# A change to a kernel

A Trainium2 kernel in raw Bass. Each change is traced through the code before it is run; then its result is given, and at the end why.

## The inputs

From the reference program:

~~~python
D_MODEL = 1024
BATCH = 1
SEQ = 256
DEPTH = 2
CHUNK = 64
Q_BLOCK = 128
SPARSE_Q_BLOCK = 64
D_MIX = D_MODEL
D_A = D_MIX // 2
D_B = D_MIX - D_A
HEAD_DIM = 64
A_HEADS = D_A // HEAD_DIM
B_HEADS = D_B // (2 * HEAD_DIM)
B_VDIM = 2 * HEAD_DIM
IDX_HEADS = 4
IDX_DIM = 64
TOPK_MAX = 256
ROPE_THETA = 500000.0
ROT_DIM = HEAD_DIM // 4
EPS = 1e-6
D_PLE = 256
NEG_INF = -1e30
D_IN = 3 * D_A + IDX_HEADS * IDX_DIM + IDX_DIM + IDX_HEADS + D_A + 4 * D_B
kernel_name = "hybrid_dsa_diffattn_sandwich_ple"
_drawn_inputs = setup_inputs
def setup_inputs(seed: int = 0) -> dict:
    key = jax.random.key(seed)
    ks = jax.random.split(key, 14)
    f32 = jnp.float32
    def nrm(k, shape, scale):
        return jax.random.normal(k, shape, f32) * scale
    return {
        "x": nrm(ks[0], (BATCH, SEQ, D_MODEL), 1.0),
        "p": nrm(ks[1], (DEPTH, BATCH, SEQ, D_PLE), 1.0),
        "pre_norm_g": 1.0 + nrm(ks[2], (DEPTH, D_MODEL), 0.02),
        "w_in": nrm(ks[3], (DEPTH, D_MODEL, D_IN), D_MODEL ** -0.5),
        "w_out": nrm(ks[4], (DEPTH, D_MIX, D_MODEL), D_MIX ** -0.5),
        "post_norm_g": 1.0 + nrm(ks[5], (DEPTH, D_MODEL), 0.02),
        "lambda_q1": nrm(ks[6], (DEPTH, HEAD_DIM), 0.1),
        "lambda_k1": nrm(ks[7], (DEPTH, HEAD_DIM), 0.1),
        "lambda_q2": nrm(ks[8], (DEPTH, HEAD_DIM), 0.1),
        "lambda_k2": nrm(ks[9], (DEPTH, HEAD_DIM), 0.1),
        "subln_g": 1.0 + nrm(ks[10], (DEPTH, B_VDIM), 0.02),
        "w_ple_gate": nrm(ks[11], (DEPTH, D_MODEL, D_MODEL), D_MODEL ** -0.5),
        "w_ple_proj": nrm(ks[12], (DEPTH, D_PLE, D_MODEL), D_PLE ** -0.5),
        "ple_norm_g": 1.0 + nrm(ks[13], (DEPTH, D_MODEL), 0.02),
    }
def setup_inputs(seed=0):
    import zlib
    import numpy as np
    out = dict(_drawn_inputs(seed))
    spreads = {}
    factors = {}
    for name, (base, spread) in spreads.items():
        noise = np.random.default_rng([zlib.crc32(name.encode()), seed]).standard_normal(out[name].shape)
        drawn = base * np.exp(spread * noise) if base else spread * noise
        out[name] = __import__('jax').numpy.asarray(drawn.astype(out[name].dtype))
    for name, factor in factors.items():
        out[name] = (out[name] * factor).astype(out[name].dtype)
    return out
~~~

## The kernel

This version passes the check below. Parts that the changes do not touch are left out, as marked.

~~~python
import math
from contextlib import ExitStack
import concourse.bass as bass
from concourse import mybir
DEPTH, SEQ, D_MODEL, D_PLE = 2, 256, 1024, 256
P = 128
NB = SEQ // P
KT = D_MODEL // P
HEAD = 64
CHUNK = 64
TOPK = min(256, SEQ // 4)
D_HALF = D_MODEL // 2
A_HEADS, B_HEADS, IDX_HEADS = 8, 4, 4
ROT = HEAD // 4
EPS = 1e-6
NEG = -1e30
INADMISSIBLE = -1e38
TAKEN = -3e38
IDX_W = IDX_HEADS * HEAD + HEAD + IDX_HEADS
N = 512
_sizes = [D_HALF, D_HALF, D_HALF, IDX_HEADS * HEAD, HEAD, IDX_HEADS, D_HALF, D_HALF, D_HALF, D_HALF, D_HALF]
_off = [sum(_sizes[:i]) for i in range(len(_sizes))]
COL = dict(QA=_off[0], KA=_off[1], VA=_off[2], IDX=_off[3], GA=_off[6], QB=_off[7], KB=_off[8], VB=_off[9],
           GB=_off[10])
KU = 2
IN_CHUNKS = ["IDX", "QB", "KB", "VB", "QA", "KA", "VA", "GA", "GB"]
UNITS = [("PLE", n, 0, KU, N) for n in range(2)]
for _c in IN_CHUNKS:
    UNITS += [(_c, 0, k, KU, IDX_W if _c == "IDX" else N) for k in range(0, KT, KU)]
for _c in ("WO", "WG"):
    UNITS += [(_c, n, k, KU, N) for n in range(2) for k in range(0, KT, KU)]
U = len(UNITS)
FIRST = {}
for _i, _u in enumerate(UNITS):
    FIRST.setdefault(_u[0], _i)
LAST_OF = {(_u[0], _u[1]): _i for _i, _u in enumerate(UNITS)}
UQ = KT // KU
B0_ORDER = [("PLE", 0), ("PLE", 1)] + [(c, 0) for c in IN_CHUNKS] + [("WO", 0), ("WO", 1), ("WG", 0), ("WG", 1)]
RAW_SLOTS, SLOTS = 5, 11
START = [1, 2, 5, 6, 7, 11, 12, 13, 15, 17, 19]
UE = KU * N
def layer_steps(L):
    out = []
    def mms(chunk, order, side):
        for i, (u, b) in enumerate(order):
            out.append(("mm", FIRST[chunk] + u, b))
            out.extend(side.get(i, ()))
    both = [(u, b) for u in range(UQ) for b in range(NB)]
    one = lambda b, n=UQ: [(u, b) for u in range(n)]
    ple = [(n, b) for n in range(2) for b in range(NB)]
    t8 = lambda src, b: [("t8", src, b, 0), ("t8", src, b, 1)]
    if L == 0:
        out += [("pT", 0), ("pre", 0, 0)]
        mms("PLE", ple, {0: [("pre", 1, 0)], 2: t8("h", 0), 3: t8("h", 1)})
        mms("IDX", both, {})
        mms("QB", both, {3: [("TI", 0)], 5: [("D", 0)], 6: [("D", 1)]})
    else:
        mms("PLE", ple, {0: [("ple0", 1, 1, L - 1)] + t8("h", 0), 2: [("ple1", 1, L - 1)]})
        mms("IDX", one(0), {0: [("pre", 1, L)]})
        mms("QB", one(0), {1: t8("h", 1)})
        mms("IDX", one(1), {})
        mms("QB", one(1), {1: [("TI", 0)], 2: [("D", 0)], 3: [("D", 1)]})
    mid = [[] for _ in range(6 * len(both))]
    placed = [(0, ("TI", 1)), (1, ("T", "QB", 0)), (2, ("D", 2)), (3, ("D", 3)), (4, ("T", "QB", 1)), (5, ("lam",)),
              (10, ("T", "KB", 0)), (12, ("T", "KB", 1)), (26, ("T", "QA", 0)), (28, ("T", "QA", 1)),
              (34, ("T", "KA", 0)), (36, ("T", "KA", 1))]
    placed += [(i, ("S", n)) for n, i in enumerate([11, 13, 15, 17, 19, 21, 35, 36, 37, 38, 40, 42])]
    placed += [(i, ("E", n)) for n, i in enumerate([11, 13, 15, 17, 19, 21, 35, 36, 37, 38, 40, 42])]
    placed += [(i, ("R", n)) for n, i in enumerate([12, 14, 16, 18, 20, 22, 37, 38, 39, 40, 42, 44])]
    placed += [(i, ("PT", n)) for n, i in enumerate([17, 21, 25, 37, 38, 40, 41, 42, 44])]
    placed += [(i, ("PV", n)) for n, i in enumerate([18, 23, 26, 40, 41, 42, 43, 44, 46])]
    placed += [(19, ("hv", 0)), (21, ("hn", 0)), (27, ("hv", 1)), (29, ("hn", 1))]
    placed += [(i, ("topk", 0, r)) for r, i in enumerate([1, 2, 3, 4, 5, 6, 7, 8])]
    placed += [(i, ("topk", 1, r)) for r, i in enumerate([9, 24, 25, 26, 27, 29, 31, 32])]
    rank = {"PV": 1, "PT": 2, "T": 3, "TI": 3, "D": 3, "S": 4, "E": 4.5, "hv": 5, "hn": 6, "R": 7, "topk": 8, "lam": 9}
    for i, step in sorted(placed, key=lambda q: (q[0], rank[q[1][0]], q[1][1:])):
        mid[i].append(step)
    for c, chunk in enumerate(["KB", "VB", "QA", "KA", "VA", "GA"]):
        mms(chunk, both, dict(enumerate(mid[c * len(both):(c + 1) * len(both)])))
    mms("GB", one(0), {})
    mms("GB", one(1), {2: t8("y", 0)})
    mms("WO", one(0, 2 * UQ), {4: t8("y", 1) + [("post0", 0, 0)]})
    mms("WO", one(1, 2 * UQ), {0: [("post0", 0, 1)], 1: [("post1", 0)], 4: [("post0", 1, 0)],
                               5: t8("x", 0) + ([("pT", L + 1)] if L + 1 < DEPTH else [])})
    mms("WG", one(0, 2 * UQ), {0: [("post0", 1, 1)], 1: [("post1", 1)], 4: [("ple0", 0, 0, L)], 5: t8("x", 1)})
    mms("WG", one(1, 2 * UQ), {0: [("ple0", 0, 1, L)], 1: [("ple1", 0, L)],
                               3: [("pre", 0, L + 1)] if L + 1 < DEPTH else [], 4: [("ple0", 1, 0, L)]})
    if L + 1 == DEPTH:
        out += [("ple0", 1, 1, L), ("ple1", 1, L)]
    return out
def all_steps():
    steps = [(L, s) for L in range(DEPTH) for s in layer_steps(L)]
    last_use = {}
    for pos, (L, s) in enumerate(steps):
        if s[0] == "mm":
            last_use[L * U + s[1]] = pos
    high, low = [[] for _ in steps], [[] for _ in steps]
    at = 0
    for g in range(DEPTH * U):
        at = max(at, START[g] if g < SLOTS else last_use[g - SLOTS] + 1)
        high[at].append(g)
        low[at + (g >= SLOTS)].append(g)
    return steps, high, low
def build(nc, x, p, pre_norm_g, w_in, w_out, post_norm_g, lambda_q1, lambda_k1, lambda_q2, lambda_k2, subln_g,
          w_ple_gate, w_ple_proj, ple_norm_g, rope, out):
    fp32, f32r, bf16 = mybir.dt.float32, mybir.dt.float32r, mybir.dt.bfloat16
    ALU, ACT, AX = mybir.AluOpType, mybir.ActivationFunctionType, mybir.AxisListType
    STEPS, HIGH, LOW = all_steps()
    ctx = ExitStack()
    with ctx:
        def sb(name, shape, dt=fp32):
            return ctx.enter_context(nc.sbuf_tensor(name, shape, dt))
        def sem(name):
            return ctx.enter_context(nc.semaphore(name))
        raw = sb("raw", [P, RAW_SLOTS, UE])
        w_hi = sb("w_hi", [P, SLOTS, UE], f32r)
        w_lo = sb("w_lo", [P, SLOTS, UE], f32r)
        resid = sb("resid", [P, NB, D_MODEL])
        work = sb("work", [P, NB, D_MODEL])
        act_hi = sb("act_hi", [P, NB, KT, P], f32r)
        act_lo = sb("act_lo", [P, NB, KT, P], f32r)
        p_raw = sb("p_raw", [P, NB, D_PLE])
        p_hi = sb("p_hi", [P, NB, D_PLE // P, P], f32r)
        p_lo = sb("p_lo", [P, NB, D_PLE // P, P], f32r)
        emb = sb("emb", [P, NB, D_MODEL])
        v_all = sb("v_all", [P, NB, 2, D_HALF])
        z_idx = v_all[:, :, 0, 0:6 * HEAD]
        gate = sb("gate", [P, NB, D_HALF])
        qT = [sb("qT_b", [P, 4, SEQ]), sb("qT_a", [P, 4, SEQ])]
        kT = sb("kT", [P, 4, SEQ])
        y_mix = [[qT[g][:, :, b * P:(b + 1) * P] for b in range(NB)] for g in range(2)]
        probs = sb("probs", [P, 4, N])
        pT = sb("pT", [P, 3, 4, P])
        idxT = pT[:, 0:2, :, :].rearrange("p a t q -> p (a t q)")[:, 0:3 * SEQ].rearrange("p (j t) -> p j t", j=3)
        score = [sb("score0", [P, P]), sb("score1", [P, SEQ])]
        sel_mask = [sb("sel_mask0", [P, P], bf16), sb("sel_mask1", [P, SEQ], bf16)]
        causal = sb("causal", [P, CHUNK], bf16)
        ident = sb("ident", [P, P])
        ident16 = sb("ident16", [P, P], bf16)
        g_norm = sb("g_norm", [P, D_MODEL])
        g_ple = sb("g_ple", [P, D_MODEL])
        g_sub = sb("g_sub", [P, P])
        lam_in = sb("lam_in", [P, 4, HEAD])
        lam_s = sb("lam_s", [P, 2])
        lam_e = sb("lam_e", [P, 2])
        neg_lam = sb("neg_lam", [P, 1])
        rot_tab = sb("rot_tab", [P, NB, 2 * ROT])
# ... lines 148 to 158 left out
        rstd = sb("rstd", [P, 3, NB])
# ... lines 160 to 163 left out
        minus_half = sb("minus_half", [P, B_HEADS])
        proj = [ctx.enter_context(nc.psum_tensor(f"proj{i}", [P, N], fp32)) for i in range(4)]
        sc = [ctx.enter_context(nc.psum_tensor(f"sc{i}", [P, N], fp32)) for i in range(2)]
        tr = ctx.enter_context(nc.psum_tensor("tr", [P, N], fp32))
        pv = ctx.enter_context(nc.psum_tensor("pv", [P, N], fp32))
# ... lines 169 to 171 left out
        b0_done = sem("b0_done")
# ... lines 173 to 175 left out
        rope_in, gpost_in, gple_in, small_in = (sem(n) for n in ("rope_in", "gpost_in", "gple_in", "small_in"))
        const_done = sem("const_done")
        sq_done = [sem(f"sq_done{i}") for i in range(3)]
        var_done = [sem(f"var_done{i}") for i in range(3)]
        rstd_done = [sem(f"rstd_done{i}") for i in range(3)]
        h_done, x1_done, x2_done = sem("h_done"), sem("x1_done"), sem("x2_done")
# ... lines 182 to 194 left out
        wo_scaled, wg_sig, e_done = sem("wo_scaled"), sem("wg_sig"), sem("e_done")
        lam_sum, lam_exp, lam_done = sem("lam_sum"), sem("lam_exp"), sem("lam_done")
        dve_chain, pool_chain = sem("dve_chain"), sem("pool_chain")
        stored = sem("stored")
        def bank_of(chunk, n, b):
            if chunk == "PLE":
                return 2 * (1 - n) + b
            if chunk in ("WO", "WG"):
                return (2 if b == 0 else 0) + n
            return 2 * (IN_CHUNKS.index(chunk) % 2) + b
        def wait_sum(eng, L, chunk, n, b):
            if b == 0:
                eng.wait_ge(b0_done, L * len(B0_ORDER) + B0_ORDER.index((chunk, n)) + 1)
            else:
                eng.wait_ge(unit_used, L * U + LAST_OF[chunk, n] + 1)
        Z_ORDER = ["QB", "KB", "QA", "KA"]
        def z_view(chunk, b):
            half = Z_ORDER.index(chunk) % 2
            return work[:, b, half * N:(half + 1) * N]
        tr_steps = [s for s in layer_steps(0) if s[0] in ("TI", "T", "PT")]
        TRN = len(tr_steps)
        def tr_index(L, s):
            return L * TRN + tr_steps.index(s) + 1
        def s_task(i):
            g, r = divmod(i, 6)
            if r < 2:
                return g, 0, list(range(r, 8, 2)), P
            q, odd = divmod(r - 2, 2)
            return g, 1, [4 * q + odd, 4 * q + odd + 2], SEQ
        def pt_task(n):
            si = [0, 2, 4, 6, 7, 8, 9, 10, 11][n]
            g, b, maps, keys = s_task(si)
            return g, b, [(m // 2 if g == 0 else m, kt, si, j * keys + kt * P)
                          for j, m in enumerate(maps) for kt in range(b + 1)]
        PT_OF_S = {}
# ... lines 230 to 232 left out
        PV_GROUP = [(0, 0, [0]), (0, 1, [1, 2]), (1, 0, [3, 4]), (1, 1, [5, 6, 7, 8])]
        T8_BASE = dict(h=0, y=4, x=8)
        def t8_index(kind, b, half):
            return T8_BASE[kind] + 2 * b + half
        block = ctx.enter_context(nc.Block())
        @block.sync
        def _(sp):
            sp.dma_start(p_raw[:, :, :], p[0, 0].rearrange("(b p) d -> p b d", p=P)).then_inc(p_in[0], 16)
            for g in range(DEPTH * U):
                L, u = divmod(g, U)
                chunk, n, k0, nk, cols = UNITS[u]
                if chunk == "PLE":
                    src = w_ple_proj[L, :, n * N:(n + 1) * N]
                elif chunk == "WO":
                    src = w_out[L, k0 * P:(k0 + nk) * P, n * N:(n + 1) * N]
                elif chunk == "WG":
                    src = w_ple_gate[L, k0 * P:(k0 + nk) * P, n * N:(n + 1) * N]
                else:
                    src = w_in[L, k0 * P:(k0 + nk) * P, COL[chunk]:COL[chunk] + cols]
                if g >= RAW_SLOTS:
                    sp.wait_ge(lo_done, g - RAW_SLOTS + 1)
                sp.dma_start(raw[:, g % RAW_SLOTS, 0:nk * cols].rearrange("p (k n) -> p k n", k=nk),
                             src.rearrange("(k p) n -> p k n", p=P)).then_inc(raw_in[g % RAW_SLOTS], 16)
            for i in range(2 * NB):
                b, n = divmod(i, 2)
                sp.wait_ge(x2_done, (DEPTH - 1) * 4 + i + 1)
                sp.dma_start(out[0, b * P:(b + 1) * P, n * N:(n + 1) * N], resid[:, b, n * N:(n + 1) * N])\
                    .then_inc(stored, 16)
            sp.wait_ge(stored, 16 * 2 * NB)
        @block.gpsimd
        def _(pool):
            chain = [0]
            def link(ins):
                chain[0] += 1
                ins.then_inc(pool_chain, 1)
                pool.wait_ge(pool_chain, chain[0])
            def bcast(vec):
                return vec.partition_broadcast(P)
            def load_p(L):
                pool.dma_start(p_raw[:, :, :], p[L, 0].rearrange("(b p) d -> p b d", p=P)).then_inc(p_in[L], 16)
            def load_small(L):
                for i, v in enumerate((lambda_q1, lambda_q2, lambda_k1, lambda_k2)):
                    pool.dma_start(lam_in[:, i, :], bcast(v[L, :])).then_inc(small_in, 16)
                pool.dma_start(g_sub[:, :], bcast(subln_g[L, :])).then_inc(small_in, 16)
            link(nc.gpsimd.memset(ident[:, :], 0.0))
            link(nc.gpsimd.affine_select(out=ident[:, :], in_=ident[:, :], compare_op=ALU.not_equal, fill=1.0, base=0,
                                         pattern=[[-1, P]], channel_multiplier=1))
            nc.gpsimd.tensor_copy(ident16[:, :], ident[:, :]).then_inc(const_done, 1)
            link(nc.gpsimd.memset(causal[:, :], 0.0))
            nc.gpsimd.memset(causal[0:CHUNK, :], NEG).then_inc(const_done, 1)
            link(nc.gpsimd.memset(minus_half[:, :], -0.5))
            rot_user = [None]
            def rope_rows(view, heads, b, done, value):
                if rot_user[0]:
                    pool.wait_ge(*rot_user[0])
                rot_user[0] = (done, value)
                lo_half, hi_half = view[:, :, 0:ROT // 2], view[:, :, ROT // 2:ROT]
                def table(t, cols):
                    return t[:, b:b + 1, cols].to_broadcast([P, heads, cols.stop - cols.start])
                nc.gpsimd.tensor_tensor(rot_a[:, 0:heads, :], view[:, :, 0:ROT], table(cos2, slice(0, ROT)), ALU.mult)
                nc.gpsimd.tensor_tensor(rot_b[:, 0:heads, 0:ROT // 2], hi_half, table(sin2, slice(0, ROT // 2)),
                                        ALU.mult)
                link(nc.gpsimd.tensor_tensor(rot_b[:, 0:heads, ROT // 2:ROT], lo_half,
                                             table(sin2, slice(ROT // 2, ROT)), ALU.mult))
                nc.gpsimd.tensor_tensor(view[:, :, 0:ROT], rot_a[:, 0:heads, :], rot_b[:, 0:heads, :],
                                        ALU.add).then_inc(done, 1)
            def inv_sqrt(i, L, b):
                pool.wait_ge(var_done[i], L * 2 + b + 1)
                nc.gpsimd.tensor_tensor(rstd[:, i, b:b + 1], var[:, i, b:b + 1], minus_half[:, 0:1],
                                        ALU.pow).then_inc(rstd_done[i], 1)
            for pos, (L, s) in enumerate(STEPS):
# ... lines 304 to 333 left out
                if kind == "t8" and s[1:] == ("h", 1, 1):
                    pool.wait_ge(h_done, L * 2 + 2)
                    pool.dma_start(g_norm[:, :], bcast(post_norm_g[L, :])).then_inc(gpost_in, 16)
                    if L == 0:
                        load_small(0)
                        pool.dma_start(g_ple[:, :], bcast(ple_norm_g[0, :])).then_inc(gple_in, 16)
                if kind == "post1" and s[1] == 1 and L + 1 < DEPTH:
                    pool.wait_ge(x1_done, L * 2 + 2)
                    pool.dma_start(g_norm[:, :], bcast(pre_norm_g[L + 1, :])).then_inc(gpre_in[L + 1], 16)
                    load_small(L + 1)
                if kind == "ple1" and s[1] == 1 and s[2] + 1 < DEPTH:
                    pool.wait_ge(x2_done, s[2] * 4 + 4)
                    pool.dma_start(g_ple[:, :], bcast(ple_norm_g[s[2] + 1, :])).then_inc(gple_in, 16)
        @block.scalar
        def _(act):
            def copy(dst, src, scale=1.0):
                return nc.scalar.activation(dst, src, ACT.Copy, scale=scale)
            def square_resid(L, b):
                nc.scalar.activation(work[:, b, :], resid[:, b, :], ACT.Square, scale=D_MODEL ** -0.5,
                                     accum_out=ssq[:, 0, b, 0:1]).then_inc(sq_done[0], 1)
            for b in range(NB):
                act.dma_start(resid[:, b, :], x[0, b * P:(b + 1) * P, :]).then_inc(x_in[b], 16)
                if b == 0:
                    act.dma_start(rot_tab[:, :, :], rope.rearrange("(b p) r -> p b r", p=P)).then_inc(rope_in, 16)
                    act.dma_start(g_norm[:, :], pre_norm_g[0, :].partition_broadcast(P)).then_inc(gpre_in[0], 16)
            for pos, (L, s) in enumerate(STEPS):
                for g in HIGH[pos]:
                    nk, cols = UNITS[g % U][3:]
                    act.wait_ge(raw_in[g % RAW_SLOTS], 16 * (g // RAW_SLOTS + 1))
                    if g >= SLOTS:
                        act.wait_ge(unit_used, g - SLOTS + 1)
                    copy(w_hi[:, g % SLOTS, 0:nk * cols], raw[:, g % RAW_SLOTS, 0:nk * cols]).then_inc(hi_done, 1)
                kind = s[0]
                if kind == "mm":
                    chunk, n, k0, nk, cols = UNITS[s[1]]
                    b = s[2]
                    if s[1] != LAST_OF[chunk, n] or chunk in ("WO", "WG"):
                        continue
                    ps = proj[bank_of(chunk, n, b)]
                    wait_sum(act, L, chunk, n, b)
                    if chunk == "PLE":
                        if L > 0:
                            act.wait_ge(e_done, (L - 1) * 4 + 2 * b + n + 1)
                        copy(emb[:, b, n * N:(n + 1) * N], ps[:, :]).then_inc(ple_out, 1)
                    elif chunk == "IDX":
                        nqk = 5 * HEAD
                        copy(z_idx[:, b, 0:nqk], ps[:, 0:nqk])
                        copy(z_idx[:, b, nqk:nqk + HEAD], ps[:, 4 * HEAD:nqk])
                        copy(w_idx[:, b, :], ps[:, nqk:nqk + IDX_HEADS], IDX_HEADS ** -0.5).then_inc(idx_out, 1)
                    elif chunk in Z_ORDER:
                        copy(z_view(chunk, b), ps[:, :]).then_inc(z_out, 1)
                    elif chunk in ("VB", "VA"):
                        copy(v_all[:, b, int(chunk == "VA"), :], ps[:, :]).then_inc(v_out, 1)
                    else:
                        if chunk == "GB":
                            act.wait_ge(y_done, L * 4 + b + 1)
                        else:
                            if L > 0:
                                act.wait_ge(y_done, (L - 1) * 4 + 2 + b + 1)
                        nc.scalar.activation(gate[:, b, :], ps[:, :], ACT.Sigmoid).then_inc(sig_done, 1)
                elif kind == "pT":
                    m = s[1]
                    act.wait_ge(ptr_done, m + 1)
                    copy(p_hi[:, :, :, :].rearrange("p b k t -> p (b k t)"), pv[:, :]).then_inc(p_hi_done, 1)
                elif kind == "pre":
                    b, M = s[1:]
                    if M == 0:
                        act.wait_ge(x_in[b], 16)
                    else:
                        act.wait_ge(x2_done, (M - 1) * 4 + 2 * b + 2)
                    square_resid(M, b)
                elif kind == "t8":
                    i = t8_index(s[1], s[2], s[3])
                    act.wait_ge(t8_done, L * 12 + i + 1)
                    copy(act_hi[:, s[2], 4 * s[3]:4 * s[3] + 4, :].rearrange("p k t -> p (k t)"),
                         sc[s[3]][:, :]).then_inc(at_hi, 1)
                elif kind == "TI":
                    b = s[1]
                    act.wait_ge(tr_done, tr_index(L, s))
                    copy(idxT[:, :, b * P:(b + 1) * P], tr[:, 0:3 * P].rearrange("p (j t) -> p j t", j=3))\
                        .then_inc(tr_out, 1)
                elif kind == "T":
                    chunk, b = s[1:]
                    act.wait_ge(tr_done, tr_index(L, s))
                    dst = qT[int(chunk[1] == "A")] if chunk[0] == "Q" else kT
                    copy(dst[:, :, b * P:(b + 1) * P], tr[:, :].rearrange("p (j t) -> p j t", j=4),
                         HEAD ** -0.5 if chunk[0] == "Q" else 1.0).then_inc(tr_out, 1)
                elif kind == "D":
                    i = s[1]
                    act.wait_ge(dots_done, L * 4 + i + 1)
                    w = 2 * P * (i // 2 + 1)
                    nc.scalar.activation(probs[:, i, 0:w], sc[i % 2][:, 0:w], ACT.Relu, scale=HEAD ** -0.5)\
                        .then_inc(relu_done, 1)
                elif kind == "E":
                    i = s[1]
                    g, b, maps, keys = s_task(i)
                    act.wait_ge(max_done, L * 12 + i + 1)
                    if i < 4:
                        act.wait_ge(score_done, L * 2 + i // 2 + 1)
                    elif i - 4 in PT_OF_S:
                        act.wait_ge(tr_done, tr_index(L, ("PT", PT_OF_S[i - 4])))
                    else:
                        act.wait_ge(mix_done, L * 3 + (i - 4) // 2 + 1)
                    for j, m in enumerate(maps):
                        last = nc.scalar.activation(probs[:, i % 4, j * keys:(j + 1) * keys],
# ... lines 439 to 442 left out
                elif kind == "PT":
                    n = s[1]
                    act.wait_ge(tr_done, tr_index(L, s))
                    if n >= 3:
                        act.wait_ge(pv_done, L * 9 + n - 2)
                    copy(pT[:, n % 3, :, :].rearrange("p t q -> p (t q)"), tr[:, :]).then_inc(tr_out, 1)
                elif kind == "PV":
                    for g, b, members in PV_GROUP:
                        if g == 0 and s[1] == members[-1]:
                            act.wait_ge(pv_done, L * 9 + members[-1] + 1)
                            act.wait_ge(mix_done, L * 3 + (1 if b == 0 else 3))
                            for h in range(B_HEADS):
                                last = nc.scalar.activation(y_mix[0][b][:, h, :], pv[:, h * P:(h + 1) * P],
                                                            ACT.Square, scale=row_rec[:, 0, b, 2 * h:2 * h + 1],
                                                            accum_out=ssq_h[:, b, h:h + 1])
                            last.then_inc(sqh_done, 1)
                elif kind == "post0":
                    b, n = s[1:]
                    wait_sum(act, L, "WO", n, b)
                    nc.scalar.activation(work[:, b, n * N:(n + 1) * N], proj[bank_of("WO", n, b)][:, :], ACT.Square,
                                         scale=D_MODEL ** -0.5, accum_out=ssq[:, 1, b, n:n + 1]).then_inc(sq_done[1], 1)
                elif kind == "ple0":
                    b, n, M = s[1:]
                    wait_sum(act, M, "WG", n, b)
                    half = work[:, b, n * N:(n + 1) * N]
                    nc.scalar.activation(half, proj[bank_of("WG", n, b)][:, :], ACT.Sigmoid).then_inc(wg_sig, 1)
                    act.wait_ge(e_done, M * 4 + 2 * b + n + 1)
                    if 2 * b + n:
                        act.wait_ge(sq_done[2], M * 4 + 2 * b + n)
                    nc.scalar.activation(gate[:, 1, :], half, ACT.Square, scale=D_MODEL ** -0.5,
                                         accum_out=ssq[:, 2, b, n:n + 1]).then_inc(sq_done[2], 1)
                elif kind == "lam":
                    act.wait_ge(lam_sum, L + 1)
                    nc.scalar.activation(lam_e[:, :], lam_s[:, :], ACT.Exp).then_inc(lam_exp, 1)
        @block.vector
        def _(dve):
            chain = [0]
            def link(ins):
                chain[0] += 1
                ins.then_inc(dve_chain, 1)
                dve.wait_ge(dve_chain, chain[0])
            def lambda_of(L):
                lam_init = 0.8 - 0.6 * math.exp(-0.3 * L)
                dve.wait_ge(small_in, 16 * 5 * (L + 1))
                link(nc.vector.tensor_tensor(lam_in[:, 0:2, :], lam_in[:, 0:2, :], lam_in[:, 2:4, :], ALU.mult))
                nc.vector.tensor_reduce(lam_s[:, :], lam_in[:, 0:2, :], AX.X, ALU.add).then_inc(lam_sum, 1)
                nc.vector.tensor_scalar(g_sub[:, :], g_sub[:, :], 1.0 - lam_init, None, ALU.mult)
                dve.wait_ge(lam_exp, L + 1)
                nc.vector.tensor_scalar(neg_lam[:, :], lam_e[:, 1:2], lam_e[:, 0:1], -lam_init, ALU.subtract, ALU.add)\
                    .then_inc(lam_done, 1)
            def add_eps(i, L, b, parts):
                dve.wait_ge(sq_done[i], parts * (L * 2 + b + 1))
                if parts == 2:
                    nc.vector.tensor_scalar(var[:, i, b:b + 1], ssq[:, i, b, 0:1], ssq[:, i, b, 1:2], EPS, ALU.add,
                                            ALU.add).then_inc(var_done[i], 1)
                else:
                    nc.vector.tensor_scalar(var[:, i, b:b + 1], ssq[:, i, b, 0:1], EPS, None, ALU.add)\
                        .then_inc(var_done[i], 1)
            for pos, (L, s) in enumerate(STEPS):
                for g in LOW[pos]:
                    nk, cols = UNITS[g % U][3:]
                    dve.wait_ge(hi_done, g + 1)
                    nc.vector.tensor_tensor(w_lo[:, g % SLOTS, 0:nk * cols], raw[:, g % RAW_SLOTS, 0:nk * cols],
                                            w_hi[:, g % SLOTS, 0:nk * cols].bitcast(fp32), ALU.subtract)\
                        .then_inc(lo_done, 1)
                kind = s[0]
                if kind == "mm":
# ... lines 510 to 514 left out
                    i = L * 4 + (0 if g else 2) + b + 1
                    dve.wait_ge(sig_done, i)
                    nc.vector.tensor_tensor(gate[:, b, :], proj[bank_of(chunk, n, b)][:, :], gate[:, b, :], ALU.mult)\
                        .then_inc(glu_done, 1)
                    dve.wait_ge(glu_done, i)
                    dve.wait_ge(pv_out, L * 4 + 2 * g + b + 1)
                    nc.vector.tensor_tensor(y_mix[g][b], y_mix[g][b],
                                            gate[:, b, :].rearrange("p (j t) -> p j t", j=4), ALU.mult)\
                        .then_inc(y_done, 1)
                elif kind == "pT":
                    m = s[1]
                    dve.wait_ge(p_hi_done, m + 1)
                    nc.vector.tensor_tensor(p_lo[:, :, :, :].rearrange("p b k t -> p (b k t)"), pv[:, :],
                                            p_hi[:, :, :, :].rearrange("p b k t -> p (b k t)").bitcast(fp32),
                                            ALU.subtract).then_inc(p_lo_done, 1)
                elif kind == "pre":
                    b, M = s[1:]
                    add_eps(0, M, b, 1)
                    dve.wait_ge(rstd_done[0], M * 2 + b + 1)
                    dve.wait_ge(gpre_in[M], 16)
                    nc.vector.scalar_tensor_tensor(work[:, b, :], resid[:, b, :], rstd[:, 0, b:b + 1], g_norm[:, :],
                                                   ALU.mult, ALU.mult).then_inc(h_done, 1)
                elif kind == "t8":
                    i = t8_index(s[1], s[2], s[3])
                    dve.wait_ge(at_hi, L * 12 + i + 1)
                    nc.vector.tensor_tensor(act_lo[:, s[2], 4 * s[3]:4 * s[3] + 4, :].rearrange("p k t -> p (k t)"),
                                            sc[s[3]][:, :],
                                            act_hi[:, s[2], 4 * s[3]:4 * s[3] + 4, :].rearrange("p k t -> p (k t)")
                                            .bitcast(fp32), ALU.subtract).then_inc(at_lo, 1)
                elif kind == "D":
# ... lines 545 to 547 left out
                    keys = (b + 1) * P
                    dve.wait_ge(relu_done, L * 4 + s[1] + 1)
                    for h in range(IDX_HEADS):
                        r = probs[:, 2 * b + h % 2, (h // 2) * keys:(h // 2 + 1) * keys]
# ... lines 552 to 560 left out
                elif kind == "topk":
                    b, r = s[1:]
                    keys = (b + 1) * P
                    if r == 0:
                        dve.wait_ge(score_done, L * 2 + b + 1)
                        link(nc.vector.memset(score[b][0:CHUNK, keys - CHUNK:keys], INADMISSIBLE))
                    link(nc.vector.max(top8[:, :], score[b][:, :]))
# ... lines 568 to 571 left out
                elif kind == "S":
                    i = s[1]
                    g, b, maps, keys = s_task(i)
                    dve.wait_ge(s_done, L * 12 + i + 1)
                    if L * 12 + i >= 2:
                        dve.wait_ge(exp_done, L * 12 + i - 1)
                    nc.vector.tensor_reduce(neg_max[:, i % 2, 0:len(maps)],
                                            sc[i % 2][:, :].rearrange("p (m k) -> p m k", k=keys), AX.X, ALU.max,
                                            negate=True).then_inc(max_done, 1)
                elif kind == "R":
                    i = s[1]
                    g, b, maps, keys = s_task(i)
                    dve.wait_ge(exp_done, L * 12 + i + 1)
                    own = slice(maps[0], maps[-1] + 1, 2)
                    rec = nc.vector.reciprocal(row_rec[:, g, b, own], row_sum[:, g, b, own])
                    if g == 0 and i % 2:
                        link(rec)
                        if L * 3 + i // 2:
                            dve.wait_ge(mix_done, L * 3 + i // 2)
                        for j, m in enumerate(maps):
                            ins = nc.vector.scalar_tensor_tensor(mix_c[:, j:j + 1], row_rec[:, 0, b, m:m + 1],
# ... lines 593 to 602 left out
                elif kind == "PV":
                    for gi, (g, b, members) in enumerate(PV_GROUP):
                        if s[1] != members[-1]:
                            continue
                        if g == 1:
                            dve.wait_ge(pv_done, L * 9 + members[-1] + 1)
                            dve.wait_ge(rec_done, L * 6 + (2 if b == 0 else 6))
                            nc.vector.tensor_tensor(
                                y_mix[1][b].rearrange("p j (h d) -> p j h d", d=HEAD),
# ... lines 612 to 615 left out
                elif kind == "hv":
                    b = s[1]
                    dve.wait_ge(sqh_done, L * 2 + b + 1)
                    nc.vector.tensor_scalar(var_h[:, b, :], ssq_h[:, b, :], 1.0 / P, EPS, ALU.mult, ALU.add)\
                        .then_inc(varh_done, 1)
                elif kind == "hn":
                    b = s[1]
                    dve.wait_ge(rstdh_done, L * 2 + b + 1)
                    link(nc.vector.tensor_tensor(scale_h[:, b, :], rstd_h[:, b, :],
                                                 row_rec[:, 0, b, :].rearrange("p (h c) -> p h c", c=2)[:, :, 0],
                                                 ALU.mult))
                    for h in range(B_HEADS):
                        ins = nc.vector.scalar_tensor_tensor(
                            y_mix[0][b][:, h, :], pv[:, h * P:(h + 1) * P],
                            scale_h[:, b, h:h + 1], g_sub[:, :], ALU.mult, ALU.mult)
                    ins.then_inc(pv_out, 1)
                elif kind == "lam":
                    lambda_of(L)
                elif kind == "post1":
                    b = s[1]
                    add_eps(1, L, b, 2)
                    dve.wait_ge(rstd_done[1], L * 2 + b + 1)
                    dve.wait_ge(gpost_in, 16 * (L + 1))
                    for n in range(2):
                        nc.vector.scalar_tensor_tensor(work[:, b, n * N:(n + 1) * N],
                                                       proj[bank_of("WO", n, b)][:, :], rstd[:, 1, b:b + 1],
                                                       g_norm[:, n * N:(n + 1) * N], ALU.mult, ALU.mult)\
                            .then_inc(wo_scaled, 1)
                    dve.wait_ge(wo_scaled, L * 4 + 2 * b + 2)
                    nc.vector.tensor_tensor(resid[:, b, :], resid[:, b, :], work[:, b, :], ALU.add)\
                        .then_inc(x1_done, 1)
                elif kind == "ple0":
                    b, n, M = s[1:]
                    half = work[:, b, n * N:(n + 1) * N]
                    dve.wait_ge(wg_sig, M * 4 + 2 * b + n + 1)
                    nc.vector.tensor_tensor(half, half, emb[:, b, n * N:(n + 1) * N], ALU.mult).then_inc(e_done, 1)
                elif kind == "ple1":
                    b, M = s[1:]
                    add_eps(2, M, b, 2)
                    dve.wait_ge(rstd_done[2], M * 2 + b + 1)
                    dve.wait_ge(gple_in, 16 * (M + 1))
                    for n in range(2):
                        cols = slice(n * N, (n + 1) * N)
                        link(nc.vector.scalar_tensor_tensor(work[:, b, cols], work[:, b, cols], rstd[:, 2, b:b + 1],
                                                            g_ple[:, cols], ALU.mult, ALU.mult))
                        nc.vector.tensor_tensor(resid[:, b, cols], resid[:, b, cols], work[:, b, cols], ALU.add)\
                            .then_inc(x2_done, 1)
        @block.tensor
        def _(pe):
            def wait_bank(L, chunk, n, b):
                prev = L - 1
                if chunk == "PLE":
                    if L > 0:
                        pe.wait_ge(wg_sig, prev * 4 + (1 if n == 0 else 3) + b)
                elif chunk == "IDX":
                    pe.wait_ge(ple_out, L * 4 + 2 + b + 1)
                elif chunk == "QB":
                    pe.wait_ge(ple_out, L * 4 + b + 1)
                elif chunk == "KB":
                    pe.wait_ge(idx_out, L * 2 + b + 1)
                elif chunk == "VB":
                    pe.wait_ge(z_out, L * 8 + b + 1)
                elif chunk == "QA":
                    pe.wait_ge(z_out, L * 8 + 2 + b + 1)
                elif chunk == "KA":
                    pe.wait_ge(v_out, L * 4 + b + 1)
                elif chunk == "VA":
                    pe.wait_ge(z_out, L * 8 + 4 + b + 1)
                elif chunk == "GA":
                    pe.wait_ge(z_out, L * 8 + 6 + b + 1)
                elif chunk == "GB":
                    pe.wait_ge(v_out, L * 4 + 2 + b + 1)
                elif chunk == "WO":
                    pe.wait_ge(glu_done, L * 4 + 2 * b + n + 1)
                else:
                    pe.wait_ge(wo_scaled, L * 4 + 2 * b + n + 1)
            def wait_tr(L, s):
                i = tr_index(L, s)
                if i > 1:
                    pe.wait_ge(tr_out, i - 1)
            pe.wait_ge(const_done, 2)
            for pos, (L, s) in enumerate(STEPS):
                kind = s[0]
                if kind == "mm":
                    u, b = s[1:]
                    g = L * U + u
                    chunk, n, k0, nk, cols = UNITS[u]
                    ps = proj[bank_of(chunk, n, b)][:, 0:cols]
                    if k0 == 0:
                        wait_bank(L, chunk, n, b)
                    pe.wait_ge(lo_done, g + 1)
                    if chunk == "PLE":
                        pe.wait_ge(p_lo_done, L + 1)
                        src_hi, src_lo = p_hi, p_lo
# ... lines 710 to 735 left out
                elif kind == "t8":
# ... lines 737 to 742 left out
                    else:
                        pe.wait_ge(x1_done, L * 2 + b + 1)
                    if i in (4, 5):
                        pe.wait_ge(exp_done, L * 12 + 7 + i)
# ... lines 747 to 838 left out
_INS = ["x", "p", "pre_norm_g", "w_in", "w_out", "post_norm_g", "lambda_q1", "lambda_k1", "lambda_q2", "lambda_k2",
        "subln_g", "w_ple_gate", "w_ple_proj", "ple_norm_g"]
def kernel(**inputs):
# ... lines 842 to 847 left out
    for name in _INS:
        a = _np.ascontiguousarray(inputs[name])
        arrays[f"in_{name}_dram"] = a
        args.append(nc.dram_tensor(f"in_{name}_dram", a.shape, _mybir.dt.from_np(a.dtype), kind="ExternalInput").ap())
# ... lines 852 to 856 left out
    args.append(nc.dram_tensor("rope_dram", table.shape, _mybir.dt.float32, kind="ExternalInput").ap())
    args.append(nc.dram_tensor("out_0_dram", (1, SEQ, D_MODEL), _mybir.dt.float32, kind="ExternalOutput").ap())
# ... lines 859 to 862 left out
~~~

## The check

Each version is built for the chip and then run in the instruction-level simulator with its race detector on. The run must end, and the outputs must be finite and agree with the reference within bounds. A version can fail by a data race, a semaphore race, a deadlock, NaN or inf, wrong values, a read of memory that it has not written, or a refusal by the build. The simulator fills memory that was never written with NaN and refuses most reads of bytes that still belong to an earlier tile. The race detector takes semaphore waits and drains, with what follows from them, as order. Queue order serves between TensorE's matmuls and transposes, except in the row-tile case below; on another engine it does not order a compute instruction's write after an earlier compute instruction's read, whatever the distance. It also counts as data races, when nothing orders them, two engines on one PSUM bank and 32-partition quadrant, reads included; two matmuls from different row tiles of one tiling mode into one bank and quadrant; and two Pool instructions in which different Q7 cores both read or both write the same 16 partitions, the cores being counted from each operand's start partition. A wait on an engine's compute instruction covers its earlier compute instructions. Most reads of SBUF or PSUM bytes last written under another tensor's name are refused, padding included.

## Change 1, to the kernel above

~~~diff
--- before.py
+++ after.py
@@ -35,9 +35,11 @@
     FIRST.setdefault(_u[0], _i)
 LAST_OF = {(_u[0], _u[1]): _i for _i, _u in enumerate(UNITS)}
 UQ = KT // KU
+HOLD = 5
+WARM = 8
 B0_ORDER = [("PLE", 0), ("PLE", 1)] + [(c, 0) for c in IN_CHUNKS] + [("WO", 0), ("WO", 1), ("WG", 0), ("WG", 1)]
 RAW_SLOTS, SLOTS = 5, 11
-START = [1, 2, 5, 6, 7, 11, 12, 13, 15, 17, 19]
+START = [1, 2, 5, 6, 7, 11, 12, 13, 15, 17, 19] + [20 + 4 * i // 3 for i in range(12)]
 UE = KU * N
 def layer_steps(L):
     out = []
@@ -55,8 +57,9 @@
         mms("IDX", both, {})
         mms("QB", both, {3: [("TI", 0)], 5: [("D", 0)], 6: [("D", 1)]})
     else:
-        mms("PLE", ple, {0: [("ple0", 1, 1, L - 1)] + t8("h", 0), 2: [("ple1", 1, L - 1)]})
-        mms("IDX", one(0), {0: [("pre", 1, L)]})
+        out += [("ple0", 1, 1, L - 1)] + t8("h", 0)
+        mms("PLE", ple, {0: [("ple1", 1, L - 1)], 2: [("pre", 1, L)]})
+        mms("IDX", one(0), {})
         mms("QB", one(0), {1: t8("h", 1)})
         mms("IDX", one(1), {})
         mms("QB", one(1), {1: [("TI", 0)], 2: [("D", 0)], 3: [("D", 1)]})
@@ -96,8 +99,17 @@
             last_use[L * U + s[1]] = pos
     high, low = [[] for _ in steps], [[] for _ in steps]
     at = 0
+    hold = set()
+    for pos, (L, s) in enumerate(steps):
+        if s[0] == "ple0" and L and s[1:3] == (1, 1):
+            hold |= set(range(pos, pos + HOLD))
     for g in range(DEPTH * U):
-        at = max(at, START[g] if g < SLOTS else last_use[g - SLOTS] + 1)
+        at = START[g] if g < len(START) else at + 1
+        if g >= SLOTS:
+            at = max(at, last_use[g - SLOTS] + 1)
+        if g >= len(START):
+            while steps[at][1][0] != "mm" or at in hold:
+                at += 1
         high[at].append(g)
         low[at + (g >= SLOTS)].append(g)
     return steps, high, low
@@ -129,6 +141,7 @@
         qT = [sb("qT_b", [P, 4, SEQ]), sb("qT_a", [P, 4, SEQ])]
         kT = sb("kT", [P, 4, SEQ])
         y_mix = [[qT[g][:, :, b * P:(b + 1) * P] for b in range(NB)] for g in range(2)]
+        e_g = [qT[b][:, :, :].rearrange("p j t -> p (j t)") for b in range(NB)]
         probs = sb("probs", [P, 4, N])
         pT = sb("pT", [P, 3, 4, P])
         idxT = pT[:, 0:2, :, :].rearrange("p a t q -> p (a t q)")[:, 0:3 * SEQ].rearrange("p (j t) -> p j t", j=3)
@@ -274,13 +287,13 @@
                 for i, v in enumerate((lambda_q1, lambda_q2, lambda_k1, lambda_k2)):
                     pool.dma_start(lam_in[:, i, :], bcast(v[L, :])).then_inc(small_in, 16)
                 pool.dma_start(g_sub[:, :], bcast(subln_g[L, :])).then_inc(small_in, 16)
+            nc.gpsimd.memset(minus_half[:, :], -0.5)
             link(nc.gpsimd.memset(ident[:, :], 0.0))
             link(nc.gpsimd.affine_select(out=ident[:, :], in_=ident[:, :], compare_op=ALU.not_equal, fill=1.0, base=0,
                                          pattern=[[-1, P]], channel_multiplier=1))
             nc.gpsimd.tensor_copy(ident16[:, :], ident[:, :]).then_inc(const_done, 1)
             link(nc.gpsimd.memset(causal[:, :], 0.0))
             nc.gpsimd.memset(causal[0:CHUNK, :], NEG).then_inc(const_done, 1)
-            link(nc.gpsimd.memset(minus_half[:, :], -0.5))
             rot_user = [None]
             def rope_rows(view, heads, b, done, value):
                 if rot_user[0]:
@@ -351,6 +364,8 @@
             def square_resid(L, b):
                 nc.scalar.activation(work[:, b, :], resid[:, b, :], ACT.Square, scale=D_MODEL ** -0.5,
                                      accum_out=ssq[:, 0, b, 0:1]).then_inc(sq_done[0], 1)
+            act.wait_ge(const_done, 2)
+            copy(lam_e[:, :], minus_half[:, 0:2])
             for b in range(NB):
                 act.dma_start(resid[:, b, :], x[0, b * P:(b + 1) * P, :]).then_inc(x_in[b], 16)
                 if b == 0:
@@ -459,7 +474,9 @@
                 elif kind == "post0":
                     b, n = s[1:]
                     wait_sum(act, L, "WO", n, b)
-                    nc.scalar.activation(work[:, b, n * N:(n + 1) * N], proj[bank_of("WO", n, b)][:, :], ACT.Square,
+                    if b == 1:
+                        act.wait_ge(sq_done[1], L * 4 + n + 1)
+                    nc.scalar.activation(gate[:, n, :], proj[bank_of("WO", n, b)][:, :], ACT.Square,
                                          scale=D_MODEL ** -0.5, accum_out=ssq[:, 1, b, n:n + 1]).then_inc(sq_done[1], 1)
                 elif kind == "ple0":
                     b, n, M = s[1:]
@@ -631,35 +648,35 @@
                     ins.then_inc(pv_out, 1)
                 elif kind == "lam":
                     lambda_of(L)
+                elif kind == "post0":
+                    b, n = s[1:]
+                    wait_sum(dve, L, "WO", n, b)
+                    dve.wait_ge(gpost_in, 16 * (L + 1))
+                    nc.vector.tensor_tensor(work[:, b, n * N:(n + 1) * N], proj[bank_of("WO", n, b)][:, :],
+                                            g_norm[:, n * N:(n + 1) * N], ALU.mult).then_inc(wo_scaled, 1)
                 elif kind == "post1":
                     b = s[1]
                     add_eps(1, L, b, 2)
                     dve.wait_ge(rstd_done[1], L * 2 + b + 1)
-                    dve.wait_ge(gpost_in, 16 * (L + 1))
-                    for n in range(2):
-                        nc.vector.scalar_tensor_tensor(work[:, b, n * N:(n + 1) * N],
-                                                       proj[bank_of("WO", n, b)][:, :], rstd[:, 1, b:b + 1],
-                                                       g_norm[:, n * N:(n + 1) * N], ALU.mult, ALU.mult)\
-                            .then_inc(wo_scaled, 1)
-                    dve.wait_ge(wo_scaled, L * 4 + 2 * b + 2)
-                    nc.vector.tensor_tensor(resid[:, b, :], resid[:, b, :], work[:, b, :], ALU.add)\
-                        .then_inc(x1_done, 1)
+                    nc.vector.scalar_tensor_tensor(resid[:, b, :], work[:, b, :], rstd[:, 1, b:b + 1], resid[:, b, :],
+                                                   ALU.mult, ALU.add).then_inc(x1_done, 1)
                 elif kind == "ple0":
                     b, n, M = s[1:]
                     half = work[:, b, n * N:(n + 1) * N]
                     dve.wait_ge(wg_sig, M * 4 + 2 * b + n + 1)
                     nc.vector.tensor_tensor(half, half, emb[:, b, n * N:(n + 1) * N], ALU.mult).then_inc(e_done, 1)
+                    dve.wait_ge(e_done, M * 4 + 2 * b + n + 1)
+                    dve.wait_ge(gple_in, 16 * (M + 1))
+                    link(nc.vector.tensor_tensor(e_g[b][:, n * N:(n + 1) * N], half, g_ple[:, n * N:(n + 1) * N],
+                                                 ALU.mult))
                 elif kind == "ple1":
                     b, M = s[1:]
                     add_eps(2, M, b, 2)
                     dve.wait_ge(rstd_done[2], M * 2 + b + 1)
-                    dve.wait_ge(gple_in, 16 * (M + 1))
                     for n in range(2):
                         cols = slice(n * N, (n + 1) * N)
-                        link(nc.vector.scalar_tensor_tensor(work[:, b, cols], work[:, b, cols], rstd[:, 2, b:b + 1],
-                                                            g_ple[:, cols], ALU.mult, ALU.mult))
-                        nc.vector.tensor_tensor(resid[:, b, cols], resid[:, b, cols], work[:, b, cols], ALU.add)\
-                            .then_inc(x2_done, 1)
+                        nc.vector.scalar_tensor_tensor(resid[:, b, cols], e_g[b][:, cols], rstd[:, 2, b:b + 1],
+                                                       resid[:, b, cols], ALU.mult, ALU.add).then_inc(x2_done, 1)
         @block.tensor
         def _(pe):
             def wait_bank(L, chunk, n, b):
@@ -689,11 +706,14 @@
                     pe.wait_ge(glu_done, L * 4 + 2 * b + n + 1)
                 else:
                     pe.wait_ge(wo_scaled, L * 4 + 2 * b + n + 1)
+                    pe.wait_ge(sq_done[1], L * 4 + 2 * b + n + 1)
             def wait_tr(L, s):
                 i = tr_index(L, s)
                 if i > 1:
                     pe.wait_ge(tr_out, i - 1)
             pe.wait_ge(const_done, 2)
+            for i in range(WARM):
+                nc.tensor.matmul(sc[0][:, 0:P], ident[:, :], ident[:, :], start=True, stop=True)
             for pos, (L, s) in enumerate(STEPS):
                 kind = s[0]
                 if kind == "mm":
~~~

### Trace

1. Hunks in order.
- `HOLD`, `WARM` constants; `START` gains 12 entries.
- `layer_steps`, L>0: `ple0(1,1)` and `t8("h",0)` move before the PLE matmuls; `ple1` and `pre` move earlier.
- `all_steps`: new `HIGH`/`LOW` positions; touches the issue order of `hi_done`, `lo_done`, `unit_used`.
- `e_g`: views of `qT[0]`, `qT[1]` as [128, 1024].
- Pool: the `minus_half` memset moves first and loses its `link`.
- ACT: waits `const_done` 2, copies `minus_half[:, 0:2]` to `lam_e`.
- ACT `post0`: the Square output goes to `gate[:, n, :]`; for b=1 a wait on `sq_done[1]`.
- DVE: new `post0` reads `proj[bank_of("WO", n, b)]`, writes `work`, increments `wo_scaled`; `post1` is fused; `ple0` writes `e_g`; `ple1` is fused.
- PE: `wait_bank` for WG adds `sq_done[1]`; 8 warm matmuls into `sc[0]`.

2. Placement of units. U = 2 + 36 + 16 = 54; `START` has 23 entries, the new ones 20, 21, 22, 24, 25, 26, 28, 29, 30, 32, 33, 34. Layer 0 positions: pT 0, pre 1, PLE matmuls 2, 4, 5, 8, IDX 11 to 18, QB 19 to 29, KB from 30. Can a unit be cast after its first use? g=11 (KB unit 1): max(20, last_use[0]+1=5) = 20, low 21, first use after 30. g=13: max(22, last_use[2]+1=13) = 22. g=17: max(28, last_use[6]+1=21) = 28. g=20: max(32, 30) = 32. g=21 needs last_use[10], the matmul at 32, so 33. The sequence rises, and these units lie far ahead of use. Past g=22 one unit is placed per matmul step, at least one past `last_use[g - SLOTS]`. The tight place is the L=1 boundary, where IDX and QB run `one(0)` twice before block 1: PLE, IDX, QB are 10 units, within 11 slots. `hold` blocks 5 positions: `ple0`, two `t8`, PLE matmul, `ple1`. Unit 54 needs last_use[43], WO's block 1 unit 5, long before, so the PLE units can be placed during WG. The later trips were not all enumerated; no deadlock shows in those run.

3. Reordered L>0 steps. ACT's first PLE copy (n=0, b=0) waits `e_done` 1; the copy for n=1, b=1 waits `e_done` 4, incremented by DVE's `ple0(1,1)`, now earlier than any PLE step. PE `wait_bank` for PLE waits `wg_sig` 1+b or 3+b, at most 4, and ACT issues the fourth sigmoid in the first step of the layer. `pre(1,1)` waits `x2_done` 0*4+2+2 = 4, given by `ple1(1,0)` two matmul steps before. The waits point backwards in step order.

4. `minus_half` unlinked. The next line, `link(nc.gpsimd.memset(ident...))`, waits on `pool_chain` 1, and a wait on an engine's compute instruction covers its earlier compute instructions. `inv_sqrt` comes after that wait. ACT's read follows `act.wait_ge(const_done, 2)`, incremented by later Pool instructions. Both reads are ordered.

5. ACT copy into `lam_e`. Shapes [128, 2] on both sides, fp32 SBUF. The next writer is ACT's Exp after `lam_sum` 1; DVE reaches that increment after waiting `hi_done` and `sq_done[0]`, which cover the earlier copy. The write-after-write is closed through that chain.

6. Warm matmuls. They read `ident` after `pe.wait_ge(const_done, 2)` and write `sc[0][:, 0:128]` with `start=True, stop=True`. The next writer is PE's own `t8` transpose, in queue order on the full array. ACT reads `sc[0]` after `t8_done`, which covers the warm matmuls. Nothing reads the warm results.

7. DVE `post0` against ACT `post0`. Both read the same PSUM tensor, all 128 partitions: ACT `nc.scalar.activation(gate[:, n, :], proj[bank_of("WO", n, b)][:, :], ACT.Square, ...)`, DVE `nc.vector.tensor_tensor(work[...], proj[bank_of("WO", n, b)][:, :], g_norm[...], ALU.mult)`. Banks: (b0,n0) 2, (b0,n1) 3, (b1,n0) 0, (b1,n1) 1. What orders them?
- Before the change DVE read these banks in `post1`, after `add_eps(1, L, b, 2)` waited `sq_done[1]` ≥ 2*(L*2+b+1), so after both Squares. That wait remains in `post1`, which no longer reads PSUM.
- First trip, L=0, `post0(0,0)`: ACT waits `b0_done` ≥ 0 + 11 + 1 = 12. DVE waits the same `b0_done` ≥ 12 and `gpost_in` ≥ 16, a DMA issued at `t8("h",1,1)` early in the layer.
- Does an earlier DVE wait cover the Square? The steps just before are `t8("y",1,0)` and `t8("y",1,1)`: DVE waits `at_hi` 7 and 8, ACT copies issued before the Square. A `hi_done` wait in `LOW[pos]` names a copy from `HIGH[pos-1]`, also before it. A wait covers only earlier instructions.
- Does ACT wait for DVE's read? Its `post0` has no wait on `wo_scaled`; `unit_used` and `b0_done` come from PE matmuls that do not depend on `wo_scaled` until WG.
- Second trip, `post0(0,1)`: both wait `b0_done` 13, bank 3, the same gap. Last trip, L=1, `post0(1,1)`: both wait `unit_used` ≥ 54 + 45 + 1 = 100; ACT's `sq_done[1]` ≥ 6 is its own semaphore.
The Trainium skill, page "PSUM — Partial Sum Buffer", states that ScalarE and VectorE reading one bank and quadrant at once collide, reads against reads included. The check counts this pair as a data race. Both engines are released by one increment and nothing orders them on any schedule.

8. The added PE wait. WG (n, b) waits `wo_scaled` and `sq_done[1]` at L*4+2b+n+1; for L=0 the values 1, 2, 3, 4 match the `post0` order (0,0), (0,1), (1,0), (1,1). This holds PE's overwrite behind both readers, and does nothing between the readers.

9. `gate` as Square output. `gate[:, 1, :]` was last read by DVE's `y_mix` multiply, `y_done` 4. `post0(0,0)` writes `gate[:, 0, :]` after WO block 0, which follows `t8("y",0)`; `post0(0,1)` follows ACT's `t8_done` wait for `t8("y",1)`. PE's wait for those transposes is in lines left out. The b=1 rewrite is closed by `act.wait_ge(sq_done[1], L * 4 + n + 1)`.

10. `post1` reads `work` without the removed `dve.wait_ge(wo_scaled, L * 4 + 2 * b + 2)`. The chain `var_done[1]`, `inv_sqrt`, `rstd_done[1]` starts at a DVE instruction issued after both `post0` writes, so it covers them. The value (proj·g)·rstd + resid equals the old one up to rounding.

11. `e_g`. [128, 4·256] = 1024 columns, under the `qT` names, written by linked DVE instructions before `ple1` reads. The earlier PE reads of `y_mix` precede WG, hence `wg_sig`. DVE and ACT both only read `half` after `e_done`, in SBUF. Pool's reload of `g_ple` waits `x2_done` 4, later than the last `e_g` write; the `g_norm` reload waits `x1_done` 2, later than every DVE `post0` of layer 0.

12. Weighing. The fault in step 7 is certain: the ACT and DVE reads of `proj[2]` in layer 0's `post0(0,0)` have no order between them, and the same holds on all eight trips. The steps before it showed no failure; a deadlock from the new placement was not found, though not fully enumerated. The forecast is a data race, a PSUM bank conflict between ScalarE and VectorE.

Verdict before the run: it fails with a data race (chance of passing: 3 in 100).

### Result

The version failed with a data race.

~~~text
PsumBankConflict: PSUM bank conflict (core 0): DVE READ(proj2) and the earlier Activation READ(proj2) both use PSUM bank 2, partitions 0-31, and nothing orders them: the earlier instruction is Activation instruction #156 and engine DVE is only synchronized with Activation instructions through #155.
Prior Instruction I-821 : ACT Activation wait:S[b0_done]>=12 out=[dt.float32@gate_set:[[1024, 128], [1, 512]], dt.float32@ssq_set+4:[[12, 128], [1, 1]]] in=[dt.float32@proj2_set:[[512, 128], [1, 512]], 0, 0.03125, 0] func=ActivationFunctionType.Square  update:S[sq_done1]++1
Current Instruction I-1622 : DVE TensorTensor wait:S[gpost_in]>=16 out=[dt.float32@work_set:[[2048, 128], [1, 512]]] in=[dt.float32@proj2_set:[[512, 128], [1, 512]], dt.float32@g_norm_set:[[1024, 128], [1, 512]]] op=AluOpType.mult  update:S[wo_scaled]++1
~~~

## Trying a fix

Step 7 found it: Activation #156 is the Square of `post0(0, 0)`, released by `b0_done` 12, and DVE's multiply of `proj2` passes the same count knowing Activation only through #155. DVE must wait for `sq_done[1]` at that half's count; ACT's order stays untouched.

~~~diff
--- before.py
+++ after.py
@@ -652,4 +652,5 @@
                     b, n = s[1:]
                     wait_sum(dve, L, "WO", n, b)
+                    dve.wait_ge(sq_done[1], L * 4 + 2 * b + n + 1)
                     dve.wait_ge(gpost_in, 16 * (L + 1))
                     nc.vector.tensor_tensor(work[:, b, n * N:(n + 1) * N], proj[bank_of("WO", n, b)][:, :],
~~~

Both layers issue the halves as (0,0), (0,1), (1,0), (1,1), so `L * 4 + 2 * b + n + 1` names exactly the Square of the same bank. ACT's next Square uses another bank, and PE already waits for both readers. ACT's Square waits on PE sums and its own earlier count, never on this DVE read, so no cycle appears. The remaining risk is a hidden fault later, in unit placement, the moved layer 1 steps or `e_g`. Chance of passing: 83 in 100.

The patched version passed the check.

The run confirms that one DVE wait on `sq_done[1]` orders all eight pairs of reads in the simulator; the patched version was not run on a chip. The patch cures the fault and gives up the overlap of ACT's and DVE's reads of one half. DVE's `wait_sum` and PE's added `sq_done[1]` wait for WG are now implied. Making ACT's Square wait for `wo_scaled` instead would be another place; it was not run.

## Why change 1 failed

The check and the Trainium skill, page "PSUM — Partial Sum Buffer", forbid two engines on one bank and quadrant at once, reads included. Before the change, DVE's reads stood in `post1`, behind the wait in `add_eps(1, L, b, 2)`.

A chip would be harmed whenever the two reads overlap in time: that page reports a collision error and mostly wrong data for colliding readers (not run here).

The trace in hindsight. The forecast was right, and step 7 decided it.

Step 9 rested on left-out PE waits for the `t8("y")` transposes, and step 11's "hence `wg_sig`" leans on the same lines. Step 2 left later placements unenumerated. It also says that `hold` blocks 5 positions, but the test `L and s[1:3] == (1, 1)` matches a second time, at the `ple0(1,1)` that closes layer 1. No matmul follows there, so the slip changes no placement. The patched version keeps the placement, the `gate` output and `e_g` unchanged and passes, which settles those doubts for the simulator. The trace named no second fault, and the run showed none.

To carry over. When a change lets two engines access one PSUM bank and quadrant, reads included, check that one access is ordered after the other, by a wait on its semaphore or by a chain of waits that covers it. Both waiting on the matmul's semaphore orders neither against the other.
